# A change to a kernel

A Trainium2 kernel in Tile. Each change is traced through the code before it is run; then its result is given, and at the end why.

## The inputs

From the reference program:

~~~python
D_MODEL = 1024
BATCH = 1
SEQ = 256
DEPTH = 2
N_HEADS = 16
HEAD_DIM = D_MODEL // N_HEADS
ROPE_DIM = HEAD_DIM // 4
ROPE_THETA = 500000.0
ATTN_SCALE = HEAD_DIM ** -0.5
DILATED_PAIRS = ((128, 1), (512, 4), (2048, 16))
N_DIL = len(DILATED_PAIRS)
BAND_BLOCK = 128
MOBA_BLOCK = 256
MOBA_TOPK = 3
MOBA_QCHUNK = 128
D_FF = 2816
CONV_WIDTH = 3
RMS_EPS = 1e-6
N_LAYERS_A = (DEPTH + 1) // 2
N_LAYERS_B = DEPTH // 2
kernel_name = "hybrid_dilated_moba_convffn"
_drawn_inputs = setup_inputs
def setup_inputs(seed: int = 0) -> dict:
    key = jax.random.key(seed)
    ks = jax.random.split(key, 16)
    hd_all = N_HEADS * HEAD_DIM
    def w(k, shape, fan_in):
        return jax.random.normal(k, shape, jnp.float32) * fan_in ** -0.5
    def gain(k, shape):
        return 1.0 + 0.1 * jax.random.normal(k, shape, jnp.float32)
    return {
        'x': jax.random.normal(ks[0], (BATCH, SEQ, D_MODEL), jnp.float32),
        'attn_norm': gain(ks[1], (DEPTH, D_MODEL)),
        'a_w_qkv': w(ks[2], (N_LAYERS_A, D_MODEL, 3 * N_DIL * hd_all), D_MODEL),
        'a_q_norm': gain(ks[3], (N_LAYERS_A, N_DIL, HEAD_DIM)),
        'a_k_norm': gain(ks[4], (N_LAYERS_A, N_DIL, HEAD_DIM)),
        'a_w_o': w(ks[5], (N_LAYERS_A, hd_all, D_MODEL), hd_all),
        'b_w_qkv': w(ks[6], (N_LAYERS_B, D_MODEL, 3 * hd_all), D_MODEL),
        'b_q_norm': gain(ks[7], (N_LAYERS_B, HEAD_DIM)),
        'b_k_norm': gain(ks[8], (N_LAYERS_B, HEAD_DIM)),
        'b_w_o': w(ks[9], (N_LAYERS_B, hd_all, D_MODEL), hd_all),
        'ffn_norm': gain(ks[10], (DEPTH, D_MODEL)),
        'ffn_w_up': w(ks[11], (DEPTH, D_MODEL, 2 * D_FF), D_MODEL),
        'ffn_conv_w': w(ks[12], (DEPTH, CONV_WIDTH, 2 * D_FF), CONV_WIDTH),
        'ffn_conv_b': 0.01 * jax.random.normal(ks[13], (DEPTH, 2 * D_FF), jnp.float32),
        'ffn_w_down': w(ks[14], (DEPTH, D_FF, D_MODEL), D_FF),
    }
def setup_inputs(seed=0):
    import zlib
    import numpy as np
    out = dict(_drawn_inputs(seed))
    spreads = {}
    factors = {'a_q_norm': 2.836,
     'a_k_norm': 2.823,
     'b_q_norm': 3.488,
     'b_k_norm': 3.897,
     'ffn_conv_b': 5.261}
    for name, (base, spread) in spreads.items():
        noise = np.random.default_rng([zlib.crc32(name.encode()), seed]).standard_normal(out[name].shape)
        drawn = base * np.exp(spread * noise) if base else spread * noise
        out[name] = __import__('jax').numpy.asarray(drawn.astype(out[name].dtype))
    for name, factor in factors.items():
        out[name] = (out[name] * factor).astype(out[name].dtype)
    return out
~~~

## The kernel

This version passes the check below.

~~~python
import math
from contextlib import ExitStack
import numpy as np
import concourse.bass as bass
import concourse.tile as tile
from concourse import mybir
from concourse.masks import make_identity
from concourse._compat import with_exitstack
F32 = mybir.dt.float32
F32R = mybir.dt.float32r
I32 = mybir.dt.int32
AF = mybir.ActivationFunctionType
ALU = mybir.AluOpType
AX = mybir.AxisListType
P = 128
D = 1024
S = 256
NH = 16
HD = 64
NG = 3
DFF = 2816
NFB = DFF // P
PK = 8 + 64 + 128 + 2 * 8 * NFB
EPS = 1e-6
HS = 4
SW = HS * HD
NSEC = NH // HS
NEG = -1.0e30
PAIRS = ((128, 1), (512, 4), (2048, 16))
RAW, WB, QB = 3, 8, 5
def r32(ap):
    return ap.bitcast(F32)
class Stream:
    def __init__(self, nc, pool, srcs):
        self.nc, self.pool, self.srcs = nc, pool, srcs
        self.raw, self.parts = [], []
        self.taken = self.free = 0
    def load(self, n=RAW):
        while len(self.raw) < min(len(self.srcs), len(self.parts) + n):
            src = self.srcs[len(self.raw)]
            t = self.pool.tile(list(src.shape), F32, name="raw", bufs=RAW)
            if len(src.shape) > 3 and src.shape[2] > 1:
                for i in range(src.shape[1]):
                    self.nc.sync.dma_start(t[:, i], src[:, i])
            else:
                self.nc.sync.dma_start(t, src)
            self.raw.append(t)
    def pump(self, n=1):
        for _ in range(n):
            if len(self.parts) < min(len(self.srcs), self.free + WB):
                raw = self.raw[len(self.parts)]
                hi = self.pool.tile(list(raw.shape), F32R, name="whi", bufs=WB)
                lo = self.pool.tile(list(raw.shape), F32R, name="wlo", bufs=WB)
                self.nc.scalar.activation(hi, raw, AF.Copy)
                self.nc.vector.tensor_sub(lo, raw, r32(hi))
                self.parts.append((hi, lo))
                self.load()
    def take(self, n):
        while len(self.parts) < self.taken + n:
            k = len(self.parts)
            self.pump()
            assert len(self.parts) > k
        self.taken += n
        return self.parts[self.taken - n:self.taken]
    def release(self, n):
        self.free += n
@with_exitstack
def trunk_kernel(ctx, tc, x, attn_norm, a_w_qkv, a_w_o, b_w_qkv, b_w_o, ffn_norm, ffn_w_up, ffn_w_down,
                 pack, mask_a, mask_b, out):
    nc = tc.nc
    cp = ctx.enter_context(tc.tile_pool(name="cp", bufs=1))
    wp = ctx.enter_context(tc.tile_pool(name="wp", bufs=1))
    bp = ctx.enter_context(tc.tile_pool(name="bp", bufs=1))
    sp = ctx.enter_context(tc.tile_pool(name="sp", bufs=1))
    ps = ctx.enter_context(tc.tile_pool(name="ps", bufs=1, space=bass.MemoryType.PSUM))
    ctx.enter_context(tc.manual_schedule())
    def qkv_cols(w, k0, nk, c0, n, stride):
        row = w.shape[1]
        return bass.AP(tensor=w.tensor, offset=w.offset + k0 * P * row + c0,
                       ap=[[row, P], [P * row, nk], [stride, n], [1, SW]])
    def qkv_units(w, ng):
        h3 = ng * NH * HD
        for sec in range(NSEC):
            for g in range(ng):
                c0 = g * NH * HD + sec * SW
                yield from (qkv_cols(w, 2 * u, 2, c0, 2, h3) for u in range(4))
            c0 = 2 * h3 + sec * SW
            if ng == 3:
                yield from (qkv_cols(w, 2 * u, 2, c0, 2, NH * HD) for u in range(4))
                c0 += 2 * NH * HD
            yield from (qkv_cols(w, 4 * u, 4, c0, 1, SW) for u in range(2))
    OUT_UNITS = ((0, 0), (0, 1), (1, 0), (1, 1), (0, 2), (1, 2), (0, 3), (1, 3))
    def out_units(w):
        wv = w.rearrange("(k p) n -> p k n", p=P)
        for n, u in OUT_UNITS:
            yield wv[:, 2 * u:2 * u + 2, n * 512:(n + 1) * 512]
    NPAIR = NFB // 2
    NT = 3
    def ffn_units(l):
        wu = ffn_w_up[l].rearrange("(k p) n -> p k n", p=P)
        wd = ffn_w_down[l].rearrange("(b p) n -> p b n", p=P)
        for f in range(NPAIR):
            d = 0 < f <= NPAIR - NT
            for j in range(2):
                c0 = j * DFF + f * 2 * P
                yield from (wu[:, 4 * h:4 * h + 4, c0:c0 + 2 * P] for h in range(2))
                if d:
                    yield wd[:, 2 * (f - 1) + j, :]
        for b in range(NFB - 2 * NT, NFB):
            yield wd[:, b, :]
    ws = Stream(nc, wp, [u for l, (q, ng, o) in enumerate(((a_w_qkv[0], NG, a_w_o[0]), (b_w_qkv[0], 1, b_w_o[0])))
                         for it in (qkv_units(q, ng), out_units(o), ffn_units(l)) for u in it])
    now = [0]
    pre, post = {}, {}
    def at(table, dt, fn, *args):
        table.setdefault(now[0] + dt, []).append((fn, args))
    def turn(fn, pumps=1):
        t = now[0]
        ws.pump(pumps)
        for f, a in pre.pop(t, ()):
            f(*a)
        if fn is not None:
            fn()
        for f, a in post.pop(t, ()):
            f(*a)
        now[0] += 1
    xr = cp.tile([P, 2, D], F32, name="xr")
    def gain_row(eng, src, l):
        g = cp.tile([P, D], F32, name="gain", bufs=1)
        eng.dma_start(g, src[l:l + 1, :].to_broadcast([P, D]))
        return g
    nc.sync.dma_start(xr[:, 0, :], x[0, 0:P, :])
    gain = gain_row(nc.sync, attn_norm, 0)
    ident = cp.tile([P, P], F32, name="ident")
    make_identity(nc, ident)
    ws.load(1)
    nc.sync.dma_start(xr[:, 1, :], x[0, P:S, :])
    ws.load()
    pk = cp.tile([P, PK], F32, name="pk")
    nc.gpsimd.dma_start(pk, pack)
    mA = cp.tile([P, 1152], F32, name="mA")
    nc.gpsimd.dma_start(mA, mask_a)
    mB = cp.tile([P, 384], F32, name="mB")
    nc.gpsimd.dma_start(mB, mask_b)
    gcol = pk[:, 0:8].rearrange("p (j g) -> p j g", j=2)
    tab = pk[:, 8:72].rearrange("p (c j d) -> p c j d", c=2, j=2)
    gbf = pk[:, 72:200].rearrange("p (m d) -> p m d", d=16)
    cwT = [pk[:, 200 + l * 176:376 + l * 176] for l in range(2)]
    CG = cp.tile([P, 2, 4, 2, 16], F32, name="CG")
    SG = cp.tile([P, 2, 4, 2, 16], F32, name="SG")
    for c in range(2):
        o = CG[:, c].rearrange("p g j d -> p (g j) d")
        nc.gpsimd.tensor_mul(o, tab[:, c, 0:1, :].to_broadcast([P, 8, 16]), gbf)
        o = SG[:, c].rearrange("p g j d -> p (g j) d")
        nc.gpsimd.tensor_mul(o[:, :, 0:8], tab[:, c, 1:2, 0:8].to_broadcast([P, 8, 8]), gbf[:, :, 8:16])
        nc.gpsimd.tensor_mul(o[:, :, 8:16], tab[:, c, 1:2, 8:16].to_broadcast([P, 8, 8]), gbf[:, :, 0:8])
    gqk = cp.tile([P, 4], F32, name="gqk")
    nc.gpsimd.tensor_mul(gqk, gcol[:, 0, :], gcol[:, 1, :])
    nc.gpsimd.memset(gqk[0:16, :], 1.0)
    nc.gpsimd.memset(gqk[64:80, :], 1.0)
    MAGIC = 1597463007.0
    def rsqrt_heads(ssq, scale):
        e = nc.gpsimd
        shape = [P, 2 * HS]
        v = sp.tile(shape, F32, name="rs_v", bufs=2)
        e.tensor_scalar(v, ssq, scale, EPS, op0=ALU.mult, op1=ALU.add)
        yi = sp.tile(shape, I32, name="rs_y", bufs=2)
        e.tensor_scalar(yi, v.bitcast(I32), -0.5, MAGIC, op0=ALU.mult, op1=ALU.add)
        y = yi.bitcast(F32)
        for _ in range(3):
            t = sp.tile(shape, F32, name="rs_t", bufs=2)
            e.tensor_mul(t, y, y)
            e.tensor_mul(t, t, v)
            e.tensor_scalar(t, t, -0.5, 1.5, op0=ALU.mult, op1=ALU.add)
            y2 = sp.tile(shape, F32, name="rs_y2", bufs=4)
            e.tensor_mul(y2, t, y)
            y = y2
        return y
    def rsqrt_rows(acc, scale):
        w = sp.tile([P, 4], F32, name="rn_v", bufs=2)
        nc.vector.tensor_scalar(w[:, 0:1], acc[:, 0:1], 64 * scale, 64 * EPS, op0=ALU.mult, op1=ALU.add)
        nc.vector.scalar_tensor_tensor(w[:, 1:2], acc[:, 1:2], 64 * scale, w[:, 0:1], op0=ALU.mult, op1=ALU.add)
        yi = sp.tile([P, 1], I32, name="rn_i", bufs=2)
        nc.vector.tensor_scalar(yi, w[:, 1:2].bitcast(I32), -0.5, MAGIC - 2.0 ** 31, op0=ALU.mult, op1=ALU.add)
        nc.vector.tensor_scalar_mul(w[:, 2:3], w[:, 1:2], 0.25)
        nc.vector.tensor_scalar_mul(w[:, 3:4], w[:, 1:2], 0.0625)
        y = yi.bitcast(F32)
        for i in range(3):
            t = sp.tile([P, 1], F32, name="rn_t", bufs=2)
            nc.vector.scalar_tensor_tensor(t, y, w[:, i + 1:i + 2], y, op0=ALU.mult, op1=ALU.mult)
            y2 = sp.tile([P, 1], F32, name="rn_y", bufs=4)
            nc.vector.scalar_tensor_tensor(y2, t, -3.0, y, op0=ALU.add, op1=ALU.mult)
            y = y2
        return y
    class Norm:
        def __init__(self, dst, c, gain):
            self.dst, self.c, self.gain = dst, c, gain
            self.acc = sp.tile([P, 2], F32, name="nacc", bufs=2)
        def square(self, h):
            junk = sp.tile([P, 512], F32, name="sq", bufs=2)
            nc.scalar.activation(junk, xr[:, self.c, h * 512:(h + 1) * 512], AF.Square,
                                 accum_out=self.acc[:, h:h + 1])
        def scale(self):
            r = rsqrt_rows(self.acc, 1.0 / D)
            self.xn = []
            for h in range(2):
                xn = bp.tile([P, 512], F32, name="qk", bufs=4)
                sl = slice(h * 512, (h + 1) * 512)
                nc.vector.scalar_tensor_tensor(xn, xr[:, self.c, sl], r, self.gain[:, sl], op0=ALU.mult, op1=ALU.mult)
                self.xn.append(xn)
        def transpose(self, h):
            t = ps.tile([P, 512], F32, name="acc", bufs=3)
            for k in range(4):
                nc.tensor.transpose(t[:, k * P:(k + 1) * P], self.xn[h][:, k * P:(k + 1) * P], ident)
            split_T(self.dst, h * 4, 4, self.c, t)
        def finish(self):
            self.scale()
            for h in range(2):
                self.transpose(h)
    def split_T(dst, k0, nk, c, src_ps):
        cs = slice(c * P, (c + 1) * P)
        s = src_ps[:, 0:nk * P].rearrange("p (k t) -> p k t", t=P)
        nc.scalar.activation(dst[:, k0:k0 + nk, 0, cs], s, AF.Copy)
        nc.vector.tensor_sub(dst[:, k0:k0 + nk, 1, cs], s, r32(dst[:, k0:k0 + nk, 0, cs]))
    def new_T():
        return cp.tile([P, 8, 2, S], F32R, name="xT", bufs=2)
    def new_acc():
        return ps.tile([P, 512], F32, name="acc", bufs=3)
    def mm3(acc, T, k, c, hi, lo, first, last):
        cs = slice(c * P, (c + 1) * P)
        nc.tensor.matmul(acc, T[:, k, 0, cs], hi, start=first, stop=False)
        nc.tensor.matmul(acc, T[:, k, 1, cs], hi, start=False, stop=False)
        nc.tensor.matmul(acc, T[:, k, 0, cs], lo, start=False, stop=last)
    def attention(xT, ng, g0, mask, first_hook):
        moff = [0, ng * P]
        aT = new_T()
        def product(n, done):
            nk = 4 // n
            nu = 8 // nk
            box = {}
            def part(c, u):
                def go():
                    if c == 0:
                        box[u] = ws.take(2)
                    if u == 0:
                        box["acc"] = new_acc()
                    for i, (hi, lo) in enumerate(box[u]):
                        for kk in range(nk):
                            k = (u + i) * nk + kk
                            mm3(box["acc"][:, 0:n * SW], xT, k, c, hi[:, kk].rearrange("p j n -> p (j n)"),
                                lo[:, kk].rearrange("p j n -> p (j n)"), k == 0, k == 7)
                    if c == 1:
                        ws.release(2)
                    if u + 2 == nu:
                        done(c, box["acc"])
                return go
            for c in range(2):
                for u in range(0, nu, 2):
                    yield part(c, u)
        def qk_block(g, res):
            res.append(None)
            def done(c, acc):
                qk = bp.tile([P, 512], F32, name="qk", bufs=4)
                nc.scalar.activation(qk, acc, AF.Copy)
                sq = sp.tile([P, 512], F32, name="sq", bufs=2)
                nc.scalar.activation(sq, acc, AF.Square)
                at(pre, 1, head_sums, c, qk, sq)
            def head_sums(c, qk, sq):
                ssq = sp.tile([P, 8], F32, name="qssq", bufs=2)
                nc.vector.tensor_reduce(ssq, sq.rearrange("p (h d) -> p h d", d=HD), axis=AX.X, op=ALU.add)
                at(pre, 1, rotate, c, qk, rsqrt_heads(ssq, 1.0 / HD))
            def rotate(c, qk, rs):
                t3 = qk.rearrange("p (h d) -> p h d", d=HD)
                nc.vector.tensor_mul(t3, t3, rs[:, :, None].to_broadcast([P, 8, HD]))
                t4 = qk.rearrange("p (j h d) -> p j h d", j=2, d=HD)
                ra = sp.tile([P, 2, HS, 16], F32, name="ra", bufs=1)
                rb = sp.tile([P, 2, HS, 16], F32, name="rb", bufs=1)
                cg = CG[:, c, g0 + g]
                sg = SG[:, c, g0 + g]
                nc.vector.tensor_mul(ra, t4[:, :, :, 0:16], cg[:, :, None, :].to_broadcast([P, 2, HS, 16]))
                for lo_, hi_ in ((0, 8), (8, 0)):
                    nc.vector.tensor_mul(rb[:, :, :, lo_:lo_ + 8], t4[:, :, :, hi_:hi_ + 8],
                                         sg[:, :, None, lo_:lo_ + 8].to_broadcast([P, 2, HS, 8]))
                nc.vector.tensor_add(t4[:, :, :, 0:16], ra, rb)
                at(post, 1, transpose, c, qk)
            def transpose(c, qk):
                if c == 0:
                    res[g] = (bp.tile([P, 2, 2, P], F32, name="qkT0", bufs=3),
                              bp.tile([P, 2, 2, P], F32R, name="qT1", bufs=QB),
                              bp.tile([P, 2, 2, S], F32R, name="kT", bufs=QB))
                t0, q1, kT = res[g]
                tp = new_acc()
                for i in range(4):
                    nc.tensor.transpose(tp[:, i * P:(i + 1) * P], qk[:, i * P:(i + 1) * P], ident)
                q = tp[:, 0:2 * P].rearrange("p (r t) -> p r t", r=2)
                k = tp[:, 2 * P:4 * P].rearrange("p (r t) -> p r t", r=2)
                gk = gqk[:, g0 + g:g0 + g + 1]
                cs = slice(c * P, (c + 1) * P)
                nc.scalar.activation(kT[:, :, 0, cs], k, AF.Copy, scale=gk)
                if c == 0:
                    nc.scalar.activation(t0[:, 0], q, AF.Copy)
                    nc.scalar.activation(t0[:, 1], k, AF.Copy, scale=gk)
                else:
                    nc.scalar.activation(q1[:, 0], q, AF.Copy)
                    nc.vector.tensor_sub(q1[:, 1], q, r32(q1[:, 0]))
                nc.vector.scalar_tensor_tensor(kT[:, :, 1, cs], k, gk, r32(kT[:, :, 0, cs]),
                                               op0=ALU.mult, op1=ALU.subtract)
            yield from product(2, done)
        def v_block(n, res):
            chunks = [[None, None] for _ in range(n)]
            res.extend(chunks)
            def done(c, acc):
                t = bp.tile([P, n * SW], F32, name=f"v{n}", bufs=4)
                nc.scalar.activation(t, acc[:, 0:n * SW], AF.Copy)
                for i in range(n):
                    chunks[i][c] = t[:, i * SW:(i + 1) * SW]
            yield from product(n, done)
        O, den = {}, {}
        def step_A(sec, c, heads, qkT, v):
            nb = c + 1
            w = nb * P
            n = ng * w
            Sp = ps.tile([P, 1024], F32, name="S", bufs=1)
            off = {h: (h % 2) * 512 + i // 2 * n if len(heads) > 1 else 0 for i, h in enumerate(heads)}
            for i in range(0, len(heads), 2):
                for g in range(ng):
                    for a, b in ((0, 0), (1, 0), (0, 1))[0:1 if c == 0 else 3]:
                        for h in heads[i:i + 2]:
                            pr, e = divmod(h, 2)
                            rows = slice(e * HD, (e + 1) * HD)
                            t0, q1, kT = qkT[g]
                            o = Sp[:, off[h] + g * w:off[h] + (g + 1) * w]
                            if c == 0:
                                nc.tensor.matmul(o, t0[rows, 0, pr], t0[rows, 1, pr], start=True, stop=True)
                            else:
                                nc.tensor.matmul(o, q1[rows, a, pr], kT[rows, pr, b], start=(a + b == 0),
                                                 stop=(b == 1))
            at(pre, 1, step_E, sec, c, heads, v, Sp, off, n, nb)
        def step_E(sec, c, heads, v, Sp, off, n, nb):
            if heads[0] == 0:
                den[sec, c] = sp.tile([P, HS], F32, name="den", bufs=4)
            sm = bp.tile([P, 768], F32, name="sm", bufs=2)
            mx = sp.tile([P, len(heads)], F32, name="mx", bufs=3)
            nb_ = sp.tile([P, len(heads)], F32, name="nbias", bufs=3)
            for i, h in enumerate(heads):
                sl = slice(i * n, (i + 1) * n)
                nc.vector.tensor_tensor_reduce(
                    out=sm[:, sl], in0=Sp[:, off[h]:off[h] + n], in1=mask[:, moff[c]:moff[c] + n], op0=ALU.add,
                    op1=ALU.max, scale=1.0, scalar=-3.0e38, accum_out=mx[:, i:i + 1])
                nc.vector.tensor_scalar_mul(nb_[:, i:i + 1], mx[:, i:i + 1], -(HD ** -0.5))
                nc.scalar.activation(sm[:, sl], sm[:, sl], AF.Exp, bias=nb_[:, i:i + 1], scale=HD ** -0.5,
                                     accum_out=den[sec, c][:, h:h + 1])
            at(post, 1, step_T, sec, c, heads, v, sm, n, nb)
        def step_T(sec, c, heads, v, sm, n, nb):
            tot = n * len(heads)
            Tp = ps.tile([P, 1024], F32, name="PT", bufs=1)
            for b in range(tot // P):
                nc.tensor.transpose(Tp[:, b * P:(b + 1) * P], sm[:, b * P:(b + 1) * P], ident)
            at(pre, 1, step_V, sec, c, heads, v, Tp, tot, nb)
        def step_V(sec, c, heads, v, Tp, tot, nb):
            pT = bp.tile([P, 768], F32, name="pT", bufs=2)
            nc.scalar.activation(pT[:, 0:tot], Tp[:, 0:tot], AF.Copy)
            at(post, 1, step_C, sec, c, heads, v, pT, nb)
        def step_C(sec, c, heads, v, pT, nb):
            if heads[0] == 0:
                O[sec, c] = ps.tile([P, 512], F32, name="O", bufs=1)
            nblk = ng * nb
            for i, h in enumerate(heads):
                for b in range(nblk):
                    g, kc = divmod(b, nb)
                    bb = i * nblk + b
                    nc.tensor.matmul(O[sec, c][:, h * HD:(h + 1) * HD], pT[:, bb * P:(bb + 1) * P],
                                     v[g][kc][:, h * HD:(h + 1) * HD], start=(b == 0), stop=(b == nblk - 1))
            if heads[-1] == HS - 1:
                at(pre, 1, step_N, sec, c)
        def step_N(sec, c):
            rd = sp.tile([P, HS], F32, name="rd", bufs=2)
            nc.vector.reciprocal(rd, den[sec, c])
            o = bp.tile([P, SW], F32, name="at", bufs=2)
            nc.vector.tensor_mul(o.rearrange("p (h d) -> p h d", d=HD),
                                 O[sec, c][:, 0:SW].rearrange("p (h d) -> p h d", d=HD),
                                 rd[:, :, None].to_broadcast([P, HS, HD]))
            at(post, 0, step_X, sec, c, o)
        def step_X(sec, c, o):
            tp = new_acc()
            for k in range(2):
                nc.tensor.transpose(tp[:, k * P:(k + 1) * P], o[:, k * P:(k + 1) * P], ident)
            split_T(aT, sec * 2, 2, c, tp)
        if ng == 3:
            plan = [(13, 0, (0, 1)), (16, 0, (2, 3))] + [(19 + 3 * h, 1, (h,)) for h in range(HS)]
            last = [(13, 0, (0, 1)), (15, 0, (2, 3))] + [(17 + 2 * h, 1, (h,)) for h in range(HS)]
        else:
            plan = [(5, 0, (0, 1, 2, 3)), (7, 1, (0, 1)), (9, 1, (2, 3))]
            last = plan
        base = now[0]
        for sec in range(NSEC):
            qk, v = [], []
            for s, c, heads in (plan if sec < NSEC - 1 else last):
                at(post, s, step_A, sec, c, heads, qk, v)
            gens = [qk_block(g, qk) for g in range(ng)] + ([v_block(2, v)] if ng == 3 else []) + [v_block(1, v)]
            for gen in gens:
                for fn in gen:
                    hook = first_hook.pop(now[0] - base, None)
                    if hook:
                        hook()
                    turn(fn)
        return aT
    def out_proj(aT, gain, dst, ng):
        acc, units = {}, {}
        norms = [Norm(dst, c, gain) for c in range(2)]
        def piece(c, *idx):
            def go():
                for n, u in idx:
                    if c == 0:
                        units[n, u] = ws.take(1)[0]
                    hi, lo = units[n, u]
                    if u == 0:
                        acc[n] = new_acc()
                    for kk in range(2):
                        k = 2 * u + kk
                        mm3(acc[n], aT, k, c, hi[:, kk], lo[:, kk], k == 0, k == 7)
                    if c == 1:
                        ws.release(1)
                    if u == 3:
                        sl = xr[:, c, n * 512:(n + 1) * 512]
                        nc.vector.tensor_add(sl, acc[n], sl)
                        norms[c].square(n)
                        if n == 1:
                            norms[c].scale()
                            if c == 0:
                                at(post, 2, norms[c].transpose, 0)
                                at(post, 2, norms[c].transpose, 1)
            return go
        U = OUT_UNITS
        if ng == 3:
            order = [(0, U[0:2]), (0, U[2:4]), (0, U[4:5]), (0, U[5:6]), (0, U[6:8])]
            order += [(1, U[i:i + 1]) for i in range(6)] + [(1, U[6:8])]
        else:
            order = [(0, U[0:1]), (0, U[1:2]), (0, U[2:4]), (0, U[4:5]), (0, U[5:6]), (0, U[6:8])]
            order += [(1, U[0:2]), (1, U[2:4]), (1, U[4:6]), (1, U[6:8])]
        for c, idx in order:
            turn(piece(c, *idx))
        for h in range(2):
            norms[1].transpose(h)
    def ffn(xT, l, end):
        cw = cwT[l]
        dacc = [ps.tile([P, 1024], F32, name=n, bufs=1) for n in ("S", "PT")]
        acts, dw = {}, {}
        def up(f, j, e, st):
            def go():
                if e == 0:
                    st["u"], st["acc"] = ws.take(2), new_acc()
                    st["t"] = bp.tile([P, 512], F32, name="qk", bufs=4)
                o = st["acc"][:, e * S:(e + 1) * S]
                for k in range(8):
                    hi, lo = st["u"][k // 4]
                    es = slice(e * P, (e + 1) * P)
                    nc.tensor.matmul(o, hi[:, k % 4, es], xT[:, k, 0], start=(k == 0), stop=False)
                    nc.tensor.matmul(o, hi[:, k % 4, es], xT[:, k, 1], start=False, stop=False)
                    nc.tensor.matmul(o, lo[:, k % 4, es], xT[:, k, 0], start=False, stop=(k == 7))
                if e == 1:
                    ws.release(2)
                at(pre, 1, conv, f, j, e, st)
            return go
        def conv(f, j, e, st):
            b = j * NFB + 2 * f + e
            u = st["acc"][:, e * S:(e + 1) * S]
            t = st["t"][:, e * S:(e + 1) * S]
            nc.scalar.activation(t, u, AF.Identity, bias=cw[:, 132 + b:133 + b], scale=cw[:, 88 + b:89 + b])
            nc.vector.scalar_tensor_tensor(t[:, 1:S], u[:, 0:S - 1], cw[:, 44 + b:45 + b], t[:, 1:S],
                                           op0=ALU.mult, op1=ALU.add)
            nc.vector.scalar_tensor_tensor(t[:, 2:S], u[:, 0:S - 2], cw[:, b:b + 1], t[:, 2:S],
                                           op0=ALU.mult, op1=ALU.add)
            if e == 1:
                if j == 0:
                    nc.scalar.activation(st["t"], st["t"], AF.Silu)
                    acts[f] = st["t"]
                else:
                    g = acts[f]
                    nc.vector.tensor_mul(g, g, st["t"])
                    ah = bp.tile([P, 2, 512], F32R, name="kT", bufs=QB)
                    nc.scalar.activation(ah[:, 0], g, AF.Copy)
                    nc.vector.tensor_sub(ah[:, 1], g, r32(ah[:, 0]))
                    acts[f] = ah
        def down(b, c, ns=(0, 1)):
            f, e = divmod(b, 2)
            cs = slice(e * S + c * P, e * S + (c + 1) * P)
            if b not in dw:
                dw[b] = ws.take(1)[0]
            hi, lo = dw[b]
            for n in ns:
                o = dacc[c][:, n * 512:(n + 1) * 512]
                sl = slice(n * 512, (n + 1) * 512)
                nc.tensor.matmul(o, acts[f][:, 0, cs], hi[:, sl], start=(b == 0), stop=False)
                nc.tensor.matmul(o, acts[f][:, 1, cs], hi[:, sl], start=False, stop=False)
                nc.tensor.matmul(o, acts[f][:, 0, cs], lo[:, sl], start=False, stop=(b == NFB - 1))
            if c == 1 and ns[-1] == 1:
                ws.release(1)
        def downs(b):
            def go():
                for c in range(2):
                    down(b, c)
            return go
        for f in range(NPAIR):
            for j in range(2):
                st = {}
                for e in range(2):
                    turn(up(f, j, e, st))
                if 0 < f <= NPAIR - NT:
                    turn(downs(2 * (f - 1) + j))
        rest = list(range(NFB - 2 * NT, NFB))
        def tail(c, bs, ns):
            def go():
                for b in bs:
                    down(b, c, ns)
                if bs[-1] == NFB - 1:
                    for n in ns:
                        sl = slice(n * 512, (n + 1) * 512)
                        nc.vector.tensor_add(xr[:, c, sl], dacc[c][:, sl], xr[:, c, sl])
                        end(c, n)
            return go
        turn(tail(0, rest[0:2], (0, 1)))
        turn(tail(0, rest[2:4], (0, 1)))
        turn(tail(0, rest[4:], (0,)))
        turn(tail(0, rest[4:], (1,)))
        for n in range(2):
            turn(tail(1, rest[0:3], (n,)))
            turn(tail(1, rest[3:], (n,)))
    xT = new_T()
    norms = [Norm(xT, c, gain) for c in range(2)]
    def start():
        norms[1].square(0)
        norms[1].square(1)
    def ready(n):
        for h in range(2):
            n.transpose(h)
    for h in range(2):
        norms[0].square(h)
    norms[0].scale()
    ready(norms[0])
    ws.pump(2)
    start()
    aT = attention(xT, NG, 0, mA, {1: norms[1].scale, 2: lambda: ready(norms[1])})
    gain = gain_row(nc.gpsimd, ffn_norm, 0)
    xT = new_T()
    out_proj(aT, gain, xT, NG)
    gain = gain_row(nc.gpsimd, attn_norm, 1)
    xT2 = new_T()
    norms2 = [Norm(xT2, c, gain) for c in range(2)]
    def end0(c, n):
        norms2[c].square(n)
        if n == 1:
            norms2[c].scale()
            if c == 0:
                at(post, 3, ready, norms2[0])
    ffn(xT, 0, end0)
    aT = attention(xT2, 1, 3, mB, {2: lambda: ready(norms2[1])})
    gain = gain_row(nc.gpsimd, ffn_norm, 1)
    xT = new_T()
    out_proj(aT, gain, xT, 1)
    def end1(c, n):
        sl = slice(n * 512, (n + 1) * 512)
        nc.sync.dma_start(out[0, c * P:(c + 1) * P, sl], xr[:, c, sl])
    ffn(xT, 1, end1)
_INS = ["x", "attn_norm", "a_w_qkv", "a_w_o", "b_w_qkv", "b_w_o", "ffn_norm", "ffn_w_up", "ffn_w_down"]
def _rope():
    f = np.float32
    inv = f(500000.0) ** (-np.arange(0, 16, 2, dtype=f) / f(16))
    ang = np.arange(S, dtype=f)[:, None] * inv.astype(f)[None, :]
    cos, sin = np.cos(ang).astype(f), np.sin(ang).astype(f)
    return np.stack([np.concatenate([cos, cos], 1), np.concatenate([-sin, sin], 1)], 1)
def _pack(a_q_norm, a_k_norm, b_q_norm, b_k_norm, ffn_conv_w, ffn_conv_b):
    g = np.stack([np.concatenate([a_q_norm[0], b_q_norm]), np.concatenate([a_k_norm[0], b_k_norm])])
    col = np.tile(g.transpose(2, 0, 1).reshape(HD, 8), (2, 1))
    tab = _rope().reshape(2, P, 32).transpose(1, 0, 2).reshape(P, 64)
    rows = np.broadcast_to(g[:, :, 0:16].transpose(1, 0, 2).reshape(1, 128), (P, 128))
    taps = np.concatenate([ffn_conv_w, ffn_conv_b[:, None]], 1).reshape(2, 4 * 2 * NFB, P)
    return np.concatenate([col, tab, rows, taps[0].T, taps[1].T], 1)
def _constants():
    f = np.float32
    t = np.arange(S)[:, None]
    s = np.arange(S)[None, :]
    d = t - s
    ms = [(d >= 0) & (d % dil == 0) & (d <= w) for w, dil in PAIRS]
    add = [np.where(m, f(0), f(NEG)).astype(f) for m in ms]
    mask_a = np.concatenate([m[:P, :P] for m in add] + [m[P:, :] for m in add], 1)
    caus = np.where(d >= 0, f(0), f(NEG)).astype(f)
    mask_b = np.concatenate([caus[:P, :P], caus[P:, :]], 1)
    return {"mask_a": mask_a, "mask_b": mask_b}
def kernel(**inputs):
    import concourse.bacc as _bacc
    from concourse.bass_utils import run_bass_kernel_spmd as _run
    nc = _bacc.Bacc("TRN2", target_bir_lowering=False, num_devices=1)
    arrays, args = {}, []
    inputs = {k: np.asarray(v) for k, v in inputs.items()}
    small = ("a_q_norm", "a_k_norm", "b_q_norm", "b_k_norm", "ffn_conv_w", "ffn_conv_b")
    more = {"pack": _pack(*(inputs[k] for k in small)), **_constants()}
    for name in _INS + list(more):
        a = np.ascontiguousarray(more[name] if name in more else inputs[name])
        arrays[f"in_{name}_dram"] = a
        args.append(nc.dram_tensor(f"in_{name}_dram", a.shape, mybir.dt.from_np(a.dtype), kind="ExternalInput").ap())
    args.append(nc.dram_tensor("out_0_dram", (1, S, D), F32, kind="ExternalOutput").ap())
    with tile.TileContext(nc) as tc:
        trunk_kernel(tc, *args)
    r = _run(nc, [arrays], core_ids=[0])
    return r.results[0]["out_0_dram"]
~~~

## The check

Each version is built for the chip and then run in the instruction-level simulator with its race detector on. The run must end, and the outputs must be finite and agree with the reference within bounds. A version can fail by a data race, a semaphore race, a deadlock, NaN or inf, wrong values, a read of memory that it has not written, or a refusal by the build. The simulator fills memory that was never written with NaN and refuses most reads of bytes that still belong to an earlier tile. Tile gives a tile its slot at its first write; tiles of one tag take their slots in the order in which the code first writes them, while other ready work may be reordered; a deadlock over slots is found when the kernel is built.

## Change 1, to the kernel above

~~~diff
--- before.py
+++ after.py
@@ -27,7 +27,7 @@
 NSEC = NH // HS
 NEG = -1.0e30
 PAIRS = ((128, 1), (512, 4), (2048, 16))
-RAW, WB, QB = 3, 8, 5
+RAW, WB, QB, AHEAD = 4, 8, 5, 5
 def r32(ap):
     return ap.bitcast(F32)
 class Stream:
@@ -104,19 +104,22 @@
             for j in range(2):
                 c0 = j * DFF + f * 2 * P
                 yield from (wu[:, 4 * h:4 * h + 4, c0:c0 + 2 * P] for h in range(2))
-                if d:
-                    yield wd[:, 2 * (f - 1) + j, :]
+            if d:
+                yield from (wd[:, 2 * (f - 1) + j, :] for j in range(2))
         for b in range(NFB - 2 * NT, NFB):
             yield wd[:, b, :]
     ws = Stream(nc, wp, [u for l, (q, ng, o) in enumerate(((a_w_qkv[0], NG, a_w_o[0]), (b_w_qkv[0], 1, b_w_o[0])))
                          for it in (qkv_units(q, ng), out_units(o), ffn_units(l)) for u in it])
     now = [0]
-    pre, post = {}, {}
+    first, pre, post = {}, {}, {}
     def at(table, dt, fn, *args):
         table.setdefault(now[0] + dt, []).append((fn, args))
-    def turn(fn, pumps=1):
+    def turn(fn, pump=True):
         t = now[0]
-        ws.pump(pumps)
+        for f, a in first.pop(t, ()):
+            f(*a)
+        if pump:
+            ws.pump(1 if len(ws.parts) - ws.taken >= AHEAD else 2)
         for f, a in pre.pop(t, ()):
             f(*a)
         if fn is not None:
@@ -167,13 +170,19 @@
         yi = sp.tile(shape, I32, name="rs_y", bufs=2)
         e.tensor_scalar(yi, v.bitcast(I32), -0.5, MAGIC, op0=ALU.mult, op1=ALU.add)
         y = yi.bitcast(F32)
-        for _ in range(3):
+        for cubic in (True, False):
             t = sp.tile(shape, F32, name="rs_t", bufs=2)
+            s = sp.tile(shape, F32, name="rs_s", bufs=2)
+            y2 = sp.tile(shape, F32, name="rs_y2", bufs=2)
             e.tensor_mul(t, y, y)
             e.tensor_mul(t, t, v)
-            e.tensor_scalar(t, t, -0.5, 1.5, op0=ALU.mult, op1=ALU.add)
-            y2 = sp.tile(shape, F32, name="rs_y2", bufs=4)
-            e.tensor_mul(y2, t, y)
+            if cubic:
+                e.tensor_scalar(s, t, 0.375, -1.25, op0=ALU.mult, op1=ALU.add)
+                e.tensor_mul(s, s, t)
+                e.tensor_scalar(s, s, 1.875, None, op0=ALU.add)
+            else:
+                e.tensor_scalar(s, t, -0.5, 1.5, op0=ALU.mult, op1=ALU.add)
+            e.tensor_mul(y2, s, y)
             y = y2
         return y
     def rsqrt_rows(acc, scale):
@@ -188,7 +197,7 @@
         for i in range(3):
             t = sp.tile([P, 1], F32, name="rn_t", bufs=2)
             nc.vector.scalar_tensor_tensor(t, y, w[:, i + 1:i + 2], y, op0=ALU.mult, op1=ALU.mult)
-            y2 = sp.tile([P, 1], F32, name="rn_y", bufs=4)
+            y2 = sp.tile([P, 1], F32, name="rn_y", bufs=2)
             nc.vector.scalar_tensor_tensor(y2, t, -3.0, y, op0=ALU.add, op1=ALU.mult)
             y = y2
         return y
@@ -231,7 +240,7 @@
         nc.tensor.matmul(acc, T[:, k, 0, cs], hi, start=first, stop=False)
         nc.tensor.matmul(acc, T[:, k, 1, cs], hi, start=False, stop=False)
         nc.tensor.matmul(acc, T[:, k, 0, cs], lo, start=False, stop=last)
-    def attention(xT, ng, g0, mask, first_hook):
+    def attention(xT, ng, g0, mask, chunk1):
         moff = [0, ng * P]
         aT = new_T()
         def product(n, done):
@@ -264,7 +273,7 @@
                 nc.scalar.activation(qk, acc, AF.Copy)
                 sq = sp.tile([P, 512], F32, name="sq", bufs=2)
                 nc.scalar.activation(sq, acc, AF.Square)
-                at(pre, 1, head_sums, c, qk, sq)
+                at(first, 1, head_sums, c, qk, sq)
             def head_sums(c, qk, sq):
                 ssq = sp.tile([P, 8], F32, name="qssq", bufs=2)
                 nc.vector.tensor_reduce(ssq, sq.rearrange("p (h d) -> p h d", d=HD), axis=AX.X, op=ALU.add)
@@ -310,7 +319,7 @@
             chunks = [[None, None] for _ in range(n)]
             res.extend(chunks)
             def done(c, acc):
-                t = bp.tile([P, n * SW], F32, name=f"v{n}", bufs=4)
+                t = bp.tile([P, n * SW], F32, name=f"v{n}", bufs=5 - n)
                 nc.scalar.activation(t, acc[:, 0:n * SW], AF.Copy)
                 for i in range(n):
                     chunks[i][c] = t[:, i * SW:(i + 1) * SW]
@@ -320,8 +329,11 @@
             nb = c + 1
             w = nb * P
             n = ng * w
-            Sp = ps.tile([P, 1024], F32, name="S", bufs=1)
-            off = {h: (h % 2) * 512 + i // 2 * n if len(heads) > 1 else 0 for i, h in enumerate(heads)}
+            S2 = [ps.tile([P, 512], F32, name="S", bufs=2) for _ in range(2)]
+            if len(heads) > 1:
+                place = {(h, g): (h % 2, i // 2 * n + g * w) for i, h in enumerate(heads) for g in range(ng)}
+            else:
+                place = {(h, g): divmod(g * w, 512) for h in heads for g in range(ng)}
             for i in range(0, len(heads), 2):
                 for g in range(ng):
                     for a, b in ((0, 0), (1, 0), (0, 1))[0:1 if c == 0 else 3]:
@@ -329,37 +341,50 @@
                             pr, e = divmod(h, 2)
                             rows = slice(e * HD, (e + 1) * HD)
                             t0, q1, kT = qkT[g]
-                            o = Sp[:, off[h] + g * w:off[h] + (g + 1) * w]
+                            m, off = place[h, g]
+                            o = S2[m][:, off:off + w]
                             if c == 0:
                                 nc.tensor.matmul(o, t0[rows, 0, pr], t0[rows, 1, pr], start=True, stop=True)
                             else:
                                 nc.tensor.matmul(o, q1[rows, a, pr], kT[rows, pr, b], start=(a + b == 0),
                                                  stop=(b == 1))
-            at(pre, 1, step_E, sec, c, heads, v, Sp, off, n, nb)
-        def step_E(sec, c, heads, v, Sp, off, n, nb):
+            at(pre, 1, step_E, sec, c, heads, v, S2, n, nb)
+        def step_E(sec, c, heads, v, S2, n, nb):
             if heads[0] == 0:
                 den[sec, c] = sp.tile([P, HS], F32, name="den", bufs=4)
             sm = bp.tile([P, 768], F32, name="sm", bufs=2)
-            mx = sp.tile([P, len(heads)], F32, name="mx", bufs=3)
-            nb_ = sp.tile([P, len(heads)], F32, name="nbias", bufs=3)
+            mx = sp.tile([P, 4], F32, name="mx", bufs=2)
+            nb_ = sp.tile([P, 4], F32, name="nbias", bufs=2)
+            def masked(o, m, src, mcol, width):
+                nc.vector.tensor_tensor_reduce(
+                    out=sm[:, o:o + width], in0=src, in1=mask[:, mcol:mcol + width], op0=ALU.add, op1=ALU.max,
+                    scale=1.0, scalar=-3.0e38, accum_out=mx[:, m:m + 1])
             for i, h in enumerate(heads):
                 sl = slice(i * n, (i + 1) * n)
-                nc.vector.tensor_tensor_reduce(
-                    out=sm[:, sl], in0=Sp[:, off[h]:off[h] + n], in1=mask[:, moff[c]:moff[c] + n], op0=ALU.add,
-                    op1=ALU.max, scale=1.0, scalar=-3.0e38, accum_out=mx[:, i:i + 1])
-                nc.vector.tensor_scalar_mul(nb_[:, i:i + 1], mx[:, i:i + 1], -(HD ** -0.5))
+                if len(heads) > 1:
+                    o = i // 2 * n
+                    masked(i * n, i, S2[h % 2][:, o:o + n], moff[c], n)
+                    nc.vector.tensor_scalar_mul(nb_[:, i:i + 1], mx[:, i:i + 1], -(HD ** -0.5))
+                else:
+                    masked(0, 0, S2[0], moff[c], 512)
+                    masked(512, 1, S2[1][:, 0:n - 512], moff[c] + 512, n - 512)
+                    nc.vector.tensor_scalar(nb_[:, 0:1], mx[:, 0:1], mx[:, 1:2], -(HD ** -0.5), op0=ALU.max,
+                                            op1=ALU.mult)
                 nc.scalar.activation(sm[:, sl], sm[:, sl], AF.Exp, bias=nb_[:, i:i + 1], scale=HD ** -0.5,
                                      accum_out=den[sec, c][:, h:h + 1])
             at(post, 1, step_T, sec, c, heads, v, sm, n, nb)
         def step_T(sec, c, heads, v, sm, n, nb):
             tot = n * len(heads)
-            Tp = ps.tile([P, 1024], F32, name="PT", bufs=1)
+            Tp = [ps.tile([P, 512], F32, name="PT", bufs=2) for _ in range((tot + 511) // 512)]
             for b in range(tot // P):
-                nc.tensor.transpose(Tp[:, b * P:(b + 1) * P], sm[:, b * P:(b + 1) * P], ident)
+                o = b % 4 * P
+                nc.tensor.transpose(Tp[b // 4][:, o:o + P], sm[:, b * P:(b + 1) * P], ident)
             at(pre, 1, step_V, sec, c, heads, v, Tp, tot, nb)
         def step_V(sec, c, heads, v, Tp, tot, nb):
             pT = bp.tile([P, 768], F32, name="pT", bufs=2)
-            nc.scalar.activation(pT[:, 0:tot], Tp[:, 0:tot], AF.Copy)
+            for i, t in enumerate(Tp):
+                w = min(512, tot - i * 512)
+                nc.scalar.activation(pT[:, i * 512:i * 512 + w], t[:, 0:w], AF.Copy)
             at(post, 1, step_C, sec, c, heads, v, pT, nb)
         def step_C(sec, c, heads, v, pT, nb):
             if heads[0] == 0:
@@ -376,11 +401,11 @@
         def step_N(sec, c):
             rd = sp.tile([P, HS], F32, name="rd", bufs=2)
             nc.vector.reciprocal(rd, den[sec, c])
-            o = bp.tile([P, SW], F32, name="at", bufs=2)
+            o = bp.tile([P, SW], F32, name="at", bufs=1)
             nc.vector.tensor_mul(o.rearrange("p (h d) -> p h d", d=HD),
                                  O[sec, c][:, 0:SW].rearrange("p (h d) -> p h d", d=HD),
                                  rd[:, :, None].to_broadcast([P, HS, HD]))
-            at(post, 0, step_X, sec, c, o)
+            at(post, 1, step_X, sec, c, o)
         def step_X(sec, c, o):
             tp = new_acc()
             for k in range(2):
@@ -392,18 +417,21 @@
         else:
             plan = [(5, 0, (0, 1, 2, 3)), (7, 1, (0, 1)), (9, 1, (2, 3))]
             last = plan
-        base = now[0]
         for sec in range(NSEC):
             qk, v = [], []
             for s, c, heads in (plan if sec < NSEC - 1 else last):
                 at(post, s, step_A, sec, c, heads, qk, v)
             gens = [qk_block(g, qk) for g in range(ng)] + ([v_block(2, v)] if ng == 3 else []) + [v_block(1, v)]
-            for gen in gens:
-                for fn in gen:
-                    hook = first_hook.pop(now[0] - base, None)
-                    if hook:
-                        hook()
-                    turn(fn)
+            fns = [fn for gen in gens for fn in gen]
+            if sec == 0:
+                n = 4 if ng == 3 else 3
+                lead = fns[0:2] + fns[4:4 + n // 2]
+                fns = lead + [chunk1] + fns[2:4] + fns[4 + n // 2:]
+            for fn in fns:
+                if fn is chunk1:
+                    chunk1()
+                else:
+                    turn(fn, sec > 0 or fn not in lead)
         return aT
     def out_proj(aT, gain, dst, ng):
         acc, units = {}, {}
@@ -434,17 +462,17 @@
         U = OUT_UNITS
         if ng == 3:
             order = [(0, U[0:2]), (0, U[2:4]), (0, U[4:5]), (0, U[5:6]), (0, U[6:8])]
-            order += [(1, U[i:i + 1]) for i in range(6)] + [(1, U[6:8])]
+            order += [(1, ((n, u),)) for n in range(2) for u in range(3)] + [(1, U[6:8])]
         else:
             order = [(0, U[0:1]), (0, U[1:2]), (0, U[2:4]), (0, U[4:5]), (0, U[5:6]), (0, U[6:8])]
-            order += [(1, U[0:2]), (1, U[2:4]), (1, U[4:6]), (1, U[6:8])]
+            order += [(1, U[0:2]), (1, (U[4], U[2])), (1, (U[3], U[5])), (1, U[6:8])]
         for c, idx in order:
             turn(piece(c, *idx))
         for h in range(2):
             norms[1].transpose(h)
     def ffn(xT, l, end):
         cw = cwT[l]
-        dacc = [ps.tile([P, 1024], F32, name=n, bufs=1) for n in ("S", "PT")]
+        dacc = [[ps.tile([P, 512], F32, name=t, bufs=2) for _ in range(2)] for t in ("S", "PT")]
         acts, dw = {}, {}
         def up(f, j, e, st):
             def go():
@@ -460,18 +488,20 @@
                     nc.tensor.matmul(o, lo[:, k % 4, es], xT[:, k, 0], start=False, stop=(k == 7))
                 if e == 1:
                     ws.release(2)
-                at(pre, 1, conv, f, j, e, st)
+                    at(first if f == NPAIR - 1 and j else pre, 1, conv, f, j, st)
             return go
-        def conv(f, j, e, st):
-            b = j * NFB + 2 * f + e
-            u = st["acc"][:, e * S:(e + 1) * S]
-            t = st["t"][:, e * S:(e + 1) * S]
-            nc.scalar.activation(t, u, AF.Identity, bias=cw[:, 132 + b:133 + b], scale=cw[:, 88 + b:89 + b])
-            nc.vector.scalar_tensor_tensor(t[:, 1:S], u[:, 0:S - 1], cw[:, 44 + b:45 + b], t[:, 1:S],
-                                           op0=ALU.mult, op1=ALU.add)
-            nc.vector.scalar_tensor_tensor(t[:, 2:S], u[:, 0:S - 2], cw[:, b:b + 1], t[:, 2:S],
-                                           op0=ALU.mult, op1=ALU.add)
-            if e == 1:
+        def conv(f, j, st):
+            t = st["t"]
+            us = [st["acc"][:, e * S:(e + 1) * S] for e in range(2)]
+            ts = [t[:, e * S:(e + 1) * S] for e in range(2)]
+            bs = [j * NFB + 2 * f + e for e in range(2)]
+            for u, o, b in zip(us, ts, bs):
+                nc.scalar.activation(o, u, AF.Identity, bias=cw[:, 132 + b:133 + b], scale=cw[:, 88 + b:89 + b])
+            for d, first_tap in ((1, 44), (2, 0)):
+                for u, o, b in zip(us, ts, bs):
+                    nc.vector.scalar_tensor_tensor(o[:, d:S], u[:, 0:S - d], cw[:, first_tap + b:first_tap + b + 1],
+                                                   o[:, d:S], op0=ALU.mult, op1=ALU.add)
+            if True:
                 if j == 0:
                     nc.scalar.activation(st["t"], st["t"], AF.Silu)
                     acts[f] = st["t"]
@@ -489,7 +519,7 @@
                 dw[b] = ws.take(1)[0]
             hi, lo = dw[b]
             for n in ns:
-                o = dacc[c][:, n * 512:(n + 1) * 512]
+                o = dacc[c][n]
                 sl = slice(n * 512, (n + 1) * 512)
                 nc.tensor.matmul(o, acts[f][:, 0, cs], hi[:, sl], start=(b == 0), stop=False)
                 nc.tensor.matmul(o, acts[f][:, 1, cs], hi[:, sl], start=False, stop=False)
@@ -506,8 +536,8 @@
                 st = {}
                 for e in range(2):
                     turn(up(f, j, e, st))
-                if 0 < f <= NPAIR - NT:
-                    turn(downs(2 * (f - 1) + j))
+                    if j == 1 and 0 < f <= NPAIR - NT:
+                        turn(downs(2 * (f - 1) + e))
         rest = list(range(NFB - 2 * NT, NFB))
         def tail(c, bs, ns):
             def go():
@@ -516,7 +546,7 @@
                 if bs[-1] == NFB - 1:
                     for n in ns:
                         sl = slice(n * 512, (n + 1) * 512)
-                        nc.vector.tensor_add(xr[:, c, sl], dacc[c][:, sl], xr[:, c, sl])
+                        nc.vector.tensor_add(xr[:, c, sl], dacc[c][n], xr[:, c, sl])
                         end(c, n)
             return go
         turn(tail(0, rest[0:2], (0, 1)))
@@ -540,7 +570,8 @@
     ready(norms[0])
     ws.pump(2)
     start()
-    aT = attention(xT, NG, 0, mA, {1: norms[1].scale, 2: lambda: ready(norms[1])})
+    norms[1].scale()
+    aT = attention(xT, NG, 0, mA, lambda: ready(norms[1]))
     gain = gain_row(nc.gpsimd, ffn_norm, 0)
     xT = new_T()
     out_proj(aT, gain, xT, NG)
@@ -554,7 +585,7 @@
             if c == 0:
                 at(post, 3, ready, norms2[0])
     ffn(xT, 0, end0)
-    aT = attention(xT2, 1, 3, mB, {2: lambda: ready(norms2[1])})
+    aT = attention(xT2, 1, 3, mB, lambda: ready(norms2[1]))
     gain = gain_row(nc.gpsimd, ffn_norm, 1)
     xT = new_T()
     out_proj(aT, gain, xT, 1)
~~~

### Trace

1. The hunks, in order.
 - Constants: `RAW` goes 3 to 4, and `AHEAD = 5` is new.
 - `ffn_units`: both `wd` units of a pair follow both of its `wu` groups.
 - `turn`: a `first` table runs before the pump, and the pump count is adaptive.
 - `rsqrt_heads`: one cubic step plus one Newton step, with a new tag `rs_s`. `rs_y2` and `rn_y` drop to 2 buffers.
 - `attention`: `chunk1` replaces the hooks, `head_sums` moves to `first`, and `v2` gets 3 slots.
 - S and PT become one-bank tiles with bufs=2. The single-head maximum is taken in two parts.
 - `at` gets 1 slot, and `step_X` moves from `at(post, 0, ...)` to `at(post, 1, ...)`.
 - Section 0 is reordered through `lead`.
 - `out_proj`: the chunk-1 order changes.
 - `ffn`: `conv` handles both halves, `dacc` is four tiles, and `downs` come in pairs.

2. SBUF sum, in bytes per partition.
 - cp: 8192+4096+512+2208+4608+1536+1024+1024+32+32768 = 56000.
 - wp: 4·4096 + 16·4096 = 81920.
 - bp: qk 8192, qkT0 6144, qT1 10240, kT 20480, v2 6144, v1 4096, sm 6144, pT 6144, at 1024 = 68608.
 - sp: sq 4096, ra and rb 1024, den 128, fourteen small tags at 64 = 896, giving 6144 with 32-byte slots.
 - The total is 212672, against the 208 KiB (212992) that the Trainium skill's SBUF page calls approximately usable. It fits by 320 bytes on these figures.
 - PSUM is acc 3 + S 2 + PT 2 + O 1 = 8 banks.

3. Stream in layer A's `lead`. `ws.pump(2)` gives parts = 2. Turns 0 to 3 take 2 units each without a turn pump, and `take` itself pumps, reaching parts = 8 = free + WB. Turn 4 pumps nothing because `len(self.parts) < self.free + WB` is 8 < 8. It needs no new unit, since `box[u]` was filled when c was 0, and it then releases 2. Turn 5 can pump again. The assertion holds. Units are taken in list order, because g0's four precede g1's four.

4. Are three `v2` slots enough? A three-group section has 12 + 4 + 2 = 18 turns. The next section's c=0 v2 tile is written at relative turn 31 (third slot), and its c=1 tile at 33. The last reader of the old tiles is `step_C` for h=3: A is at 28, E pre 29, T post 30, V pre 31, C post 32. The slot is free in code order before 33.

5. Score layout. For c=1 in layer A, n = 768 and `divmod(g * 256, 512)` gives (0,0), (0,256), (1,0). `masked` reads 512 columns of `S2[0]` and 256 of `S2[1]`. The maxima go to columns 0 and 1 and are joined by `op0=ALU.max` before scaling. For c=0, n = 384 and each head of the pair has its own tile. In layer B, four heads give offsets 0 and 128 in each tile, and `o = i // 2 * n` agrees. Every accessed column is written by a matmul.

6. Arithmetic. With t = v·y², the cubic factor is 1.875 − 1.25t + 0.375t², the standard third-order step. `s` and `t` are separate tiles, and `y` stays live only until `e.tensor_mul(y2, s, y)`. Two slots suffice.

7. FFN order. For 0 < f ≤ 8 the turns take j=0 (2 units), j=1 (2 units), then `downs(2 * (f - 1) + e)` after each e. The e=0 down therefore comes between the two j=1 `up` calls, but both j=1 units were taken at e=0, so the order is wu, wu, wu, wu, wd, wd. `acts[f-1]` was completed by the pre-conv in the first turn of f. This agrees with the new unit stream.

8. Does the delayed `step_X` still precede its readers? Take layer A, section 3, with turns relative to the section's start. `last` puts h=3 at 17 + 6 = 23, so A is post 23, E pre 24, T post 25, V pre 26, C post 27 and N pre 28. The changed line `at(post, 1, step_X, sec, c, o)` puts X at post 29; before, it was post 28.

9. The reader side. The section has turns 0 to 17, so `out_proj` starts at 18. Its five chunk-0 pieces take turns 18 to 22. The six single chunk-1 pieces `(n, u)` for u in 0..2 take 23 to 28. `(1, U[6:8])` takes turn 29. U[6:8] is (0,3) and (1,3), so k = 2·3 + kk = 6, 7, and `mm3(acc[n], aT, k, c, ...)` reads `aT[:, 6:8, :, 128:256]`. In `turn`, `fn()` runs before the `post` list, so these matmuls are emitted before `split_T(aT, 6, 2, 1, tp)` writes those columns.

10. Could anything else have written those bytes? `aT` is the second tile of tag `xT` (bufs=2), so it occupies the slot that the first `xT` does not hold, and nothing used that slot earlier. Only `step_X(3, 1)` writes k = 6, 7 of chunk 1. Tile derives dependencies from accesses in code order, so a later write becomes a write-after-read and cannot feed the earlier read. `manual_schedule` is not shown, but no reordering can put a write ahead of a read that was traced first. The matmuls read never-written SBUF.

11. Chunk 0 of the same section: heads (2,3) have A at 15, C at 19, N at pre 20 and X at post 21. `(0, U[6:8])` is at 22, which holds.

12. Layer B. For c=0 A is at 5, C at 9, N at 10 and X at post 11, while `(0, U[6:8])` is the sixth piece from turn 6, at turn 11. That is again a read before the write. For c=1 X is at post 15 and the last piece is at 15, with the same outcome. These slots have been used before, so they could hold another tile's bytes.

13. Layer B, section 0, reordered: qk c0 takes turns 0 and 1, v c0 takes 2, and qk c1 takes 3 and 4. `done` at 4 leads to `head_sums` first 5, `rotate` pre 6 and `transpose` post 7. `step_A` for c=1 was put into post 7 at the section's start, so it comes earlier in that list and reads `q1`, which has no write yet. This is a further fault of the same kind, met later.

14. Weighing. Slots, space, score layout and stream order close. The certain fault met first is in layer A's last `out_proj` piece, where the chunk-1 matmuls read k = 6, 7 of `aT` one post list before they are written. No schedule repairs it. The expected failure is a refused read of unwritten memory; NaN spreading from the same bytes is the less likely label.

Verdict before the run: it reads memory that it has not written, or goes out of bounds (chance of passing: 3 in 100).

### Result

The version read memory that it had not written, or went out of bounds.

~~~text
RuntimeError: Attempt to read data for sbuf tensor xT_197 (id: 52) accessed memory that's uninitialized
~~~

## Trying a fix

Steps 8 to 10: `xT_197` (id 52) is likely layer A's `aT`, read at turn 29 before the delayed `step_X`. Restoring offset 0 also mends step 12 without lengthening `out_proj`. Step 13's early `step_A` needs turn 8, after the post-7 transpose.

~~~diff
--- before.py
+++ after.py
@@ -406,5 +406,5 @@
                                  O[sec, c][:, 0:SW].rearrange("p (h d) -> p h d", d=HD),
                                  rd[:, :, None].to_broadcast([P, HS, HD]))
-            at(post, 1, step_X, sec, c, o)
+            at(post, 0, step_X, sec, c, o)
         def step_X(sec, c, o):
             tp = new_acc()
@@ -416,5 +416,5 @@
             last = [(13, 0, (0, 1)), (15, 0, (2, 3))] + [(17 + 2 * h, 1, (h,)) for h in range(HS)]
         else:
-            plan = [(5, 0, (0, 1, 2, 3)), (7, 1, (0, 1)), (9, 1, (2, 3))]
+            plan = [(5, 0, (0, 1, 2, 3)), (8, 1, (0, 1)), (9, 1, (2, 3))]
             last = plan
         for sec in range(NSEC):
~~~

The last `step_X` runs at post 28 in layer A and post 14 in layer B, before the reads at 29 and 15; chunk 0 closes at 20 and 10. Scores now start at posts 8 and 9, so S is read at pre 9 before reuse, and PT at pre 11. C falls at 12 and 13, N stays at 14. No space is added. A further hidden fault is the remaining risk, though lifetimes of `v2`, `qk` and `acc` close on recount. Chance of passing: 88 in 100.

The patched version passed the check.

The pass confirms that the two hunks together cure the faults of steps 10, 12 and 13; neither was run alone, and the patched version was not run on a chip. It gives up the one-turn delay of `step_X` in every section, though only the last needs that, and layer B's chunk-1 scores start a turn later in all sections. For step 13, `rotate` registered by `at(pre, 0, ...)` is, by the code's order, another place to mend (not run).

## Why change 1 failed

The deciding rule is in `turn`: it runs `fn()` before its `post` list, and each `post` list in the order of registration. Before the change, `at(post, 0, ...)` put X at post 28, one turn ahead of the reader. In layer B's section 0, `transpose` ran at post 6, ahead of `step_A` at post 7.

A chip would be harmed too: by the code's order the matmuls would multiply whatever bytes lay there (not run).

The trace in hindsight. The forecast was right. Steps 8 to 10 decided it. Recounted, posts 28 and 29, the 18 turns and the reader at 29 agree, as does the 212672-byte total in step 2.

Step 7 is false in a detail: "completed by the pre-conv in the first turn of f" holds only for f = 1. For f from 2 to 8, the preceding pair's last `downs` turn runs that `conv`, one turn earlier. This is harmless.

Step 10 relied on unseen scheduling; the message fits its conclusion.

Step 12's layer-B reads at turns 11 and 15 and step 13's second fault are real by the code. The failing run reached neither, and the patched version has neither.

To carry over. When a callback is delayed by a turn in a table-driven schedule, recount its turn against the first reader in every phase, the first and last sections above all, and check whether that reader runs before the callback within the same turn.
